# A change to a kernel

A Trainium2 kernel in Tile. Each change is traced through the code before it is run; then its result is given, and at the end why.

## The inputs

From the reference program:

~~~python
D_MODEL = 1024
BATCH = 1
SEQ = 2048
DEPTH = 1
DEC_BATCH = 8
DEC_SEQ = 8
PAST_LEN = 8192
PAGE_SIZE = 128
D_MIX = D_MODEL
SSD_HEADS = 8
SSD_HEAD_DIM = 64
SSD_WIDTH = SSD_HEADS * SSD_HEAD_DIM
SSD_GROUPS = 2
SSD_STATE = 64
SSD_CONV = 4
SSD_CONV_DIM = SSD_WIDTH + 2 * SSD_GROUPS * SSD_STATE
SSD_CHUNK = 128
GLA_HEADS = 4
GLA_DK = 32
GLA_DV = 64
GLA_WIDTH = GLA_HEADS * GLA_DV
GLA_RANK = 16
GLA_GATE_NORM = 16.0
GLA_CHUNK = 64
SWA_HEADS = 4
SWA_KV_HEADS = 2
SWA_HEAD_DIM = 64
SWA_WIDTH = SWA_HEADS * SWA_HEAD_DIM
SWA_REP = SWA_HEADS // SWA_KV_HEADS
WINDOW = 128
SWA_BUF = min(WINDOW, PAST_LEN)
REL_BUCKETS = 32
REL_MAX_DIST = 128
PLE_DIM = 256
EPS = 1e-6
IN_SIZES = (SSD_WIDTH, SSD_CONV_DIM, SSD_HEADS,
            GLA_HEADS * GLA_DK, GLA_HEADS * GLA_DK, GLA_WIDTH, GLA_WIDTH, GLA_RANK,
            SWA_WIDTH, SWA_KV_HEADS * SWA_HEAD_DIM, SWA_KV_HEADS * SWA_HEAD_DIM, SWA_WIDTH)
D_IN = sum(IN_SIZES)
kernel_name = 'hybrid_ssd_gla_swa_step'
~~~

The reference program's inputs, by name, type and shape:

~~~text
x_prompt: float32 [1, 2048, 1024]
x_sample: float32 [8, 8, 1024]
state_ssm: float32 [1, 8, 8, 64, 64]
state_conv: float32 [1, 8, 3, 768]
state_gla: float32 [1, 8, 4, 32, 64]
cache_swa_k: float32 [1, 8, 128, 2, 64]
cache_swa_v: float32 [1, 8, 128, 2, 64]
p_prompt: float32 [1, 1, 2048, 256]
p_sample: float32 [1, 8, 8, 256]
rel_bias: float32 [32, 4]
norm_w: float32 [1, 1024]
w_in: float32 [1, 1024, 2840]
conv_w: float32 [1, 4, 768]
conv_b: float32 [1, 768]
dt_bias: float32 [1, 8]
a_log: float32 [1, 8]
d_skip: float32 [1, 8]
ssd_norm_w: float32 [1, 512]
gla_w_gk: float32 [1, 16, 128]
gla_b_gk: float32 [1, 128]
gla_norm_w: float32 [1, 64]
q_norm_w: float32 [1, 64]
k_norm_w: float32 [1, 64]
attn_sinks: float32 [1, 4]
w_out: float32 [1, 1024, 1024]
w_pe: float32 [1, 256, 1024]
w_pg: float32 [1, 1024, 1024]
~~~

## The kernel

This version passes the check below. Parts that the changes do not touch are left out, as marked.

~~~python
from contextlib import ExitStack
from functools import partial
import concourse.bass as bass
import concourse.tile as tile
from concourse import mybir
from concourse._compat import with_exitstack
F32 = mybir.dt.float32
F32R = mybir.dt.float32r
I32 = mybir.dt.int32
BF16 = mybir.dt.bfloat16
AF = mybir.ActivationFunctionType
ALU = mybir.AluOpType
AX = mybir.AxisListType
PSUM = bass.MemoryType.PSUM
# ... lines 15 to 37 left out
class Phase:
    def __init__(self, name, boxes, plan):
        self.name, self.boxes, self.slots = name, boxes, {}
        self.plan = {k: p.split() for part in plan.split(";") for ks, p in [part.split(":")] for k in ks.split()}
    def tile(self, shape, dtype, tag=None, name=None, cap=0):
        key = tag or name
        places = self.plan[key]
        n = size = 1
        for d in shape[1:]:
            n *= int(d)
            size *= getattr(d, "cap", d)
        if dtype == BF16:
            n, size = n // 2, size // 2
        words = (max(size, cap) + 7) // 8 * 8
        s = self.slots.setdefault(key, [0, {}])
        i = s[0] % len(places)
        s[0] += 1
        if i not in s[1]:
            s[1][i] = (self.boxes[places[i]].take(self, words, F32R if dtype == F32R else F32, key), words)
        ap, room = s[1][i]
        assert words <= room, (key, words, room)
        ap = ap[0:shape[0], 0:n]
        if dtype == BF16:
            ap = ap.bitcast(dtype)
        if len(shape) > 2:
            names = "abcdef"[:len(shape) - 1]
            ap = ap.rearrange("p (%s) -> p %s" % (" ".join(names), " ".join(names)),
                              **{c: int(d) for c, d in zip(names[1:], shape[2:])})
        return ap
# ... lines 67 to 72 left out
class Order:
    def __init__(self):
        self.now, self.done, self.dense, self.chains = 0.0, {}, [], []
    def mark(self, key, lat=0.0):
        self.done[key] = self.now + lat
    def unit(self, cost, fn, *needs):
        self.dense.append((cost, fn, needs))
    def chain(self, gen, ready=0.0):
        self.chains.append([gen, ready, 0.0, ()])
# ... lines 82 to 94 left out
    def run(self):
        dense = self.dense[::-1]
# ... lines 97 to 112 left out
def hybrid_step(ctx: ExitStack, tc: tile.TileContext, I, C, O):
    nc = tc.nc
    od = Order()
    PE, V, A, G, SP = nc.tensor, nc.vector, nc.scalar, nc.gpsimd, nc.sync
    SEQ = I["x_prompt"].shape[1]
    NT = SEQ // 128
    NB = SEQ // 256
    SB = min(1, NB - 1)
# ... lines 121 to 135 left out
    const = ctx.enter_context(tc.tile_pool(name="const", bufs=1))
    wp = ctx.enter_context(tc.tile_pool(name="wp", bufs=3))
    stg = ctx.enter_context(tc.tile_pool(name="stg", bufs=2))
    up = ctx.enter_context(tc.tile_pool(name="up", bufs=2))
    wpB = ctx.enter_context(tc.tile_pool(name="wpB", bufs=2))
    room = ctx.enter_context(tc.tile_pool(name="room", bufs=1))
    boxes = {f"B{i}": Box(wpB, "w", 16384) for i in range(2)}
    for tag, size in (("Y0", 17920), ("Y1", 16384), ("Y2", 16384), ("X6", 8192), ("X7", 4096), ("X8", 4096), ("X9", 12288)):
        boxes[tag] = Box(room, tag, size)
# ... lines 145 to 149 left out
    psF = ctx.enter_context(tc.tile_pool(name="psF", bufs=2, space=PSUM))
    psT = ctx.enter_context(tc.tile_pool(name="psT", bufs=2, space=PSUM))
    psM = ctx.enter_context(tc.tile_pool(name="psM", bufs=3, space=PSUM))
    psU = ctx.enter_context(tc.tile_pool(name="psU", bufs=1, space=PSUM))
    def mps(shape, name):
        return psM.tile(shape, F32, tag="m", name=name)
    def cload(src, shape, name, dt=F32):
        t = const.tile(shape, dt, name=name)
        SP.dma_start(out=t, in_=src)
        return t
    def mm(out, lhsT, rhs, start=True, stop=True):
        PE.matmul(out, lhsT=lhsT, rhs=rhs, start=start, stop=stop)
    def tr(out, in_, idn):
        PE.transpose(out, in_, idn)
# ... lines 164 to 166 left out
    def split(src3, hi, lo, scale=1.0, raw=None, eng=V):
        nk, ncol = hi.shape[1], hi.shape[2]
        hk = max(1, 1024 // ncol) if raw is None else nk
        for k0 in range(0, nk, hk):
            k1 = min(nk, k0 + hk)
            if nk > hk or raw is None:
                raw = stg.tile([128, hk, ncol], F32, tag="raw", name="raw")
# ... lines 174 to 183 left out
        def f(k0, k1):
            return [(slice(0, 128), slice(d, d + n), slice(0, k1 - k0),
                     dram(w, k0 * 128 * ld + c, [[ld, 128], [128 * ld, k1 - k0], [1, n]])) for d, c, n in groups]
# ... lines 187 to 189 left out
    def wslot(src3, scale=1.0, pools=(wp, wp)):
        hi, lo = wide(pools[0]), wide(pools[1])
# ... lines 192 to 205 left out
    def dense(ps, pairs):
        n = len(pairs)
        for i, (lh, ll, rh, rl) in enumerate(pairs):
            mm(ps, lh, rh, i == 0, False)
            mm(ps, lh, rl, False, False)
            mm(ps, ll, rh, False, i == n - 1)
    def dense_F(ps, w, m, uh, ul):
        hi, lo = w
        s = slice(m * 128, m * 128 + 128)
        dense(ps, [(hi[:, k, s], lo[:, k, s], uh[:, k, :], ul[:, k, :]) for k in range(8)])
    def dense_T(ps, w, uh, ul, c0, rows):
        hi, lo = w
# ... lines 218 to 223 left out
        tt, c0, rows = tiles_of(b)[i]
        xt = g2.tile([128, 1024], F32, tag="xt", name="xt")
        SP.dma_start(out=xt[:rows], in_=x_s if tt == NT else x_p[128 * tt:128 * tt + 128])
# ... lines 227 to 231 left out
        A.activation(out=jk[:rows], in_=xt[:rows], func=AF.Square, scale=1.0 / 32.0, accum_out=ss[:rows])
        s2 = g2.tile([128, 1], F32, tag="s2", name="s2")
        G.tensor_scalar(out=s2[:rows], in0=ss[:rows], scalar1=EPS, scalar2=None, op0=ALU.add)
        rs = g2.tile([128, 1], F32, tag="rs", name="rs")
        G.tensor_tensor(out=rs[:rows], in0=s2[:rows], in1=mhalf[:rows, 0:1], op=ALU.pow)
        V.scalar_tensor_tensor(out=xt[:rows], in0=xt[:rows], scalar=rs[:rows, 0:1], in1=nwr[:rows],
                               op0=ALU.mult, op1=ALU.mult)
# ... lines 239 to 252 left out
                    pt = mps([128, 4, 128], "pt") if b == 0 else psU.tile([128, 4, 128], F32, tag="u", name="pt")
# ... lines 254 to 282 left out
    ident = const.tile([128, 128], F32, name="ident")
# ... lines 284 to 293 left out
    split(wsrc(w_in, D_IN, [(0, 2056, 16), (16, 1280, 8)]), wg_h[:, :, 256:280], wg_l[:, :, 256:280],
          raw=gk.tile([128, 8, 24], F32, name="raw24"))
    split(wsrc(w_in, D_IN, [(0, 1544, 256)]), wg_h[:, 0:4, 0:256], wg_l[:, 0:4, 0:256])
    load_x(0, 1)
    raw = stg.tile([128, 4, 256], F32, tag="raw", name="raw")
    for k, eng in ((4, G), (6, V)):
        split(wsrc(w_in[128 * k:128 * k + 256], D_IN, [(0, 1544, 256)]), wg_h[:, k:k + 2, 0:256], wg_l[:, k:k + 2, 0:256],
              raw=raw[:, k - 4:k - 2], eng=eng)
# ... lines 302 to 305 left out
    for k in range(0, 8, 2):
        split(wsrc(w_in[128 * k:128 * k + 256], D_IN, [(0, 1288, 256)]), w_qk[:, 0, k:k + 2], w_qk[:, 1, k:k + 2],
              raw=raw6[:, k:k + 2] if k < 6 else raw2, eng=(G, V)[k // 2 % 2])
# ... lines 309 to 313 left out
    SP.dma_start(out=wgk, in_=I["gla_w_gk"].rearrange("l r c -> (l r) c"))
    bgk = gk.tile([128, 1], F32, name="bgk")
    SP.dma_start(out=bgk, in_=dram(I["gla_b_gk"], 0, [[1, 128], [1, 1]]))
    gnw = gk.tile([128, 1], F32, name="gnw")
    for j in range(2):
        SP.dma_start(out=gnw[64 * j:64 * j + 64], in_=dram(I["gla_norm_w"], 0, [[1, 64], [1, 1]]))
    rmask = gk.tile([128, 320], F32, name="rmask")
    SP.dma_start(out=rmask, in_=C["rmask"])
    bd64 = gk.tile([128, 128], F32, name="bd64")
    SP.dma_start(out=bd64, in_=C["bd64"])
    sel8 = const.tile([64, 8], F32, name="sel8")
    SP.dma_start(out=sel8, in_=C["sel8"])
# ... lines 326 to 335 left out
    SP.dma_start(out=sg0, in_=dram(I["state_gla"], 0, [[64, 128], [128 * 64, 8], [1, 64]]))
# ... lines 337 to 339 left out
        SP.dma_start(out=relb, in_=I["rel_bias"])
        oneh = gk.tile([32, 384], F32, name="oneh")
        SP.dma_start(out=oneh, in_=C["onehot"])
        negm = gk.tile([128, 384], F32, name="negm")
        SP.dma_start(out=negm, in_=C["negmask"])
# ... lines 345 to 350 left out
        SP.dma_start(out=tv_d.rearrange("h p j -> p h j"), in_=tv)
# ... lines 352 to 358 left out
        A.activation(out=qs[b], in_=pq, func=AF.Copy, scale=float(32 ** -0.5))
# ... lines 360 to 369 left out
        tt, c0, rows = tiles_of(b)[i]
# ... lines 371 to 373 left out
        A.activation(out=vt[:rows], in_=pT[:rows, 0:256], func=AF.Copy)
        g = g2.tile([128, 16], F32, tag="gl", name="gl")
        V.tensor_copy(g[:rows], pT[:rows, 256:272])
        V.tensor_tensor(out=dt_all[:rows, tt, :], in0=pT[:rows, 272:280], in1=dtb[:rows], op=ALU.add)
# ... lines 378 to 383 left out
    def fcost(b):
        return 3.3 if b == SB else 2.62
# ... lines 386 to 397 left out
        for (tt, c0, rows), g in zip(tl, gl):
# ... lines 399 to 402 left out
        py = mps([128, n], "py")
        mm(py, wgk, glT)
        ab = g2.tile([128, n], F32, tag="ab", name="ab")
        A.activation(out=ab, in_=py, func=AF.Abs, bias=bgk[:, 0:1])
        g = g2.tile([128, n], F32, tag="g", name="g")
        V.tensor_scalar(out=g, in0=py, scalar1=bgk[:, 0:1], scalar2=0.0, op0=ALU.add, op1=ALU.min)
        A.activation(out=ab, in_=ab, func=AF.Exp, scale=-1.0)
        A.activation(out=ab, in_=ab, func=AF.Ln, bias=1.0)
        G.tensor_tensor(out=g, in0=g, in1=ab, op=ALU.subtract)
        bt = g2.tile([128, n], F32, tag="bt", name="bt")
        V.tensor_tensor_scan(out=bt, data0=rmask[:, :n], data1=g, initial=0.0, op0=ALU.mult, op1=ALU.add)
        eb = g2.tile([128, n], F32, tag="eb", name="eb")
        A.activation(out=eb, in_=bt, func=AF.Exp, scale=1.0 / 16.0)
        ke = g
        A.activation(out=ke, in_=bt, func=AF.Exp, scale=-1.0 / 16.0)
        kd = ab
        v3 = bt[:, 0:256].rearrange("p (c t) -> p c t", t=64)
        G.tensor_tensor(out=kd[:, 0:256].rearrange("p (c t) -> p c t", t=64),
                        in0=v3[:, :, 63:64].to_broadcast([128, 4, 64]), in1=v3, op=ALU.subtract)
# ... lines 422 to 425 left out
        A.activation(out=kd, in_=kd, func=AF.Exp, scale=1.0 / 16.0)
        V.tensor_tensor(out=kd, in0=kd, in1=k, op=ALU.mult)
        V.tensor_tensor(out=ke, in0=ke, in1=k, op=ALU.mult)
# ... lines 429 to 436 left out
    def gla_b(b):
# ... lines 438 to 443 left out
        for i, (tt, c0, rows) in enumerate(tl):
# ... lines 445 to 453 left out
        for i, (tt, c0, rows) in enumerate(tl):
# ... lines 455 to 486 left out
        po = mps([128, 2, 256], "po")
        halves = [(j, slice(64 * j, 64 * j + 64)) for j in range(2)]
# ... lines 489 to 497 left out
        if n > 256:
            yield 0.6, 0
            po = mps([128, 2, 64], "pos")
# ... lines 501 to 510 left out
        for po, c0, w in parts:
# ... lines 512 to 519 left out
        for tt, c0, rows in tl:
# ... lines 521 to 557 left out
        SP.dma_start(out=sink, in_=dram(I["attn_sinks"], 0, [[0, 128], [1, 4]]))
# ... lines 559 to 566 left out
        V.tensor_scalar(out=qnw, in0=qnw, scalar1=0.125, scalar2=None, op0=ALU.mult)
# ... lines 568 to 572 left out
        SP.dma_start(out=knr, in_=dram(I["k_norm_w"], 0, [[0, 128], [0, 2], [1, 64]]))
        smr = k1.tile([128, 4, 8], F32, name="smr")
        SP.dma_start(out=smr, in_=C["smr"])
# ... lines 576 to 582 left out
        tt, c0, rows = tiles_of(b)[i]
# ... lines 584 to 587 left out
        A.activation(out=sq[:rows].rearrange("p a d -> p (a d)"), in_=pT[:rows, 0:384], func=AF.Square, scale=0.125)
        ms = k2.tile([128, 6], F32, tag="ms", name="ms")
        V.tensor_reduce(out=ms[:rows], in_=sq[:rows], axis=AX.X, op=ALU.add)
        G.tensor_scalar(out=ms[:rows], in0=ms[:rows], scalar1=EPS, scalar2=None, op0=ALU.add)
        rs = k2.tile([128, 6], F32, tag="rs", name="rs")
        G.tensor_tensor(out=rs[:rows], in0=ms[:rows], in1=mhalf[:rows, 0:6], op=ALU.pow)
# ... lines 594 to 597 left out
        V.tensor_tensor(out=qk[:rows, 4:6], in0=pT[:rows, 256:384].rearrange("p (g d) -> p g d", g=2),
                        in1=bc(rs[:rows, 4:6], 2, 64), op=ALU.mult)
        vv = k0.tile([64, 128], F32, name="vvs") if tt == NT else k3.tile([128, 128], F32, tag="vv", name="vv")
        A.activation(out=vv[:rows], in_=pT[:rows, 384:512], func=AF.Copy)
# ... lines 602 to 624 left out
        for hi, lo, src_, w in ((qh, ql, pq[:, 0:2], "qnw"), (kh, kl, pq[:, 2], "knw")):
# ... lines 626 to 629 left out
    def softmax(L, mx, sk, parts, nh, K):
        nm = k2.tile([128, 4], F32, tag="nm", name="nm")
        V.tensor_scalar(out=nm[:, :nh], in0=mx[:, :nh], scalar1=-1.0, scalar2=None, op0=ALU.mult)
        es = k2.tile([128, 4], F32, tag="es", name="es")
        V.tensor_tensor(out=es[:, :nh], in0=sk, in1=mx[:, :nh], op=ALU.subtract)
        A.activation(out=es[:, :nh], in_=es[:, :nh], func=AF.Exp)
# ... lines 636 to 638 left out
        V.tensor_tensor(out=sm[:, :nh], in0=sm[:, :nh], in1=es[:, :nh], op=ALU.add)
        V.reciprocal(out=sm[:, :nh], in_=sm[:, :nh])
        for h in range(nh):
            V.tensor_scalar(out=L[:, h], in0=L[:, h], scalar1=sm[:, h:h + 1], scalar2=None, op0=ALU.mult)
    def swa_tile(tt):
# ... lines 644 to 650 left out
        mx = k2.tile([128, 4], F32, tag="mx", name="mx")
# ... lines 652 to 667 left out
            pt = mps([128, 4, 128], "ptp")
# ... lines 669 to 674 left out
        po = mps([128, 2, 128], "po")
# ... lines 676 to 679 left out
        A.activation(out=ys, in_=po, func=AF.Copy)
# ... lines 681 to 688 left out
    def swa_sample():
# ... lines 690 to 696 left out
        A.activation(out=qF, in_=pq[:, 0:2, 0:64], func=AF.Copy, scale=wc["qnw"][:, 0:1])
        kF = k0.tile([128, 64], F32, name="kFs")
        V.tensor_scalar(out=kF, in0=pq[:, 2, 0:64], scalar1=wc["knw"][:, 0:1], scalar2=None, op0=ALU.mult)
        vv = vvs[tt]
        kn = k0.tile([64, 2, 64], F32, tag="sq", cap=384, name="kns")
        V.tensor_tensor(out=kn, in0=qks[tt][0:64, 4:6], in1=wc["knr"][0:64], op=ALU.mult)
# ... lines 703 to 708 left out
        SP.dma_start(out=kc, in_=dram(I["cache_swa_k"], 0, [[128, 128], [128 * 128, 8], [1, 128]]))
# ... lines 710 to 728 left out
        mx = k0.tile([128, 4], F32, name="mxs")
# ... lines 730 to 754 left out
        po = mps([128, 8, 2, 8], "pos")
# ... lines 756 to 798 left out
    def qkv_units(b):
        for i, (tt, c0, rows) in enumerate(tiles_of(b)):
            s = place[tt]
            need = [("kF", tile_at[s - 2])] if s >= 2 else ["wqkv"]
# ... lines 803 to 816 left out
    def swa_tiles(odd):
        for tt in range(odd, NT, 2):
            yield from swa_tile(tt)
    od.chain(swa_tiles(0))
    od.chain(swa_tiles(1))
    od.chain(swa_sample())
    od.chain(every(swa_end))
    s0 = s1 = s2p = Phase("S", boxes, """ones dta acT tail dec cw cb_ dsk snw alog nea af ef xrs:Y0; halo:Y0 Y0; xr4 xr5:Y0; xr0:X7;
        xr1 xr2 xr3:X8; sones afs:Y0; xc:Y0 X9; par2 cdp decs:Y0; sst0 sst1 sst2 sst3 cio:Y1; S0s:Y1 Y1; ab:Y2 Y2; zs rr:Y2;
        ea xdt cbm:X6; xdl:X9; BT:X6 X9; th:X6 X7; S:X9 X9""")
    sc = {}
    def s_prelude():
        yield 1.5, 1.0, ("end", min(SB + 1, NB - 1))
        NH = (NT + 1) * 8
        NP = NT * 8
        ones = s1.tile([128, 128], F32, name="ones")
        G.memset(ones, 1.0)
        sones = s1.tile([64, 64], F32, name="sones")
        SP.dma_start(out=sones, in_=C["sones"])
        cw = s1.tile([128, 6, 4], F32, name="cw")
        for k in range(4):
# ... lines 838 to 845 stand in the diff
        snw = s1.tile([128, 4], F32, name="snw")
# ... lines 847 to 852 stand in the diff
        dtw = s1.tile([128, 4, NH], F32, tag="xrs", cap=544, name="dtw")
        ee, sx, s2_, ac = (dtw[:, i] for i in range(4))
        A.activation(out=ee, in_=dtf, func=AF.Abs)
        A.activation(out=ee, in_=ee, func=AF.Exp, scale=-1.0)
        V.tensor_scalar(out=sx, in0=ee, scalar1=2.0, scalar2=None, op0=ALU.add)
        V.reciprocal(out=sx, in_=sx)
        V.tensor_tensor(out=sx, in0=sx, in1=ee, op=ALU.mult)
        V.tensor_tensor(out=s2_, in0=sx, in1=sx, op=ALU.mult)
# ... lines 861 to 866 left out
        dta = s1.tile([128, NT + 1, 8], F32, name="dta")
        V.scalar_tensor_tensor(out=dta, in0=dt_all, scalar=-1.0, in1=bc(nea, 1, NT + 1), op0=ALU.mult, op1=ALU.mult)
        dtaf = dta.rearrange("p t h -> p (t h)")
        yield 0.8, 12.0
        acT = s1.tile([128, NT + 1, 8], F32, name="acT")
        tail = s1.tile([128, NT + 1, 8], F32, name="tail")
        dec = s1.tile([128, NT, 4], F32, name="dec")
        pc = mps([128, NP], "pc")
        mm(pc, tri, dtaf[:, 0:NP])
        V.tensor_copy(acT[:, 0:NT].rearrange("p t h -> p (t h)"), pc)
# ... lines 877 to 920 left out
    xrs, xcs, halos, zss, sst, pre = {}, {}, {}, {}, [], {}
# ... lines 922 to 924 left out
    def silu2(acc):
        th = s2p.tile([128, 2, Cols(acc.shape[2], 320)], F32, tag="th", name="th")
# ... lines 927 to 947 left out
    def u_x(b, m):
# ... lines 949 to 955 left out
        A.activation(out=xr[:, 3:259], in_=pf[:, 0:256], func=AF.Copy)
# ... lines 957 to 961 left out
        A.activation(out=xc[:, m], in_=pf, func=AF.Identity, scale=sc["cw"][:, m, 3:4], bias=sc["cb_"][:, m:m + 1])
# ... lines 963 to 967 left out
        if m == 5:
            if b == NB - 1:
                c_weights(0)
            silu2(xc[:, 4:6])
            od.mark(("bc", b), LAT["bc"])
        if m in (1, 3):
            silu2(xc[:, m - 1:m + 1])
        if m == 3:
            od.mark(("x", b), LAT["x"])
            if b == NB - 1:
                c_weights(1)
# ... lines 979 to 985 stand in the diff
        A.activation(out=th[:, 0], in_=pf, func=AF.Tanh)
        V.scalar_tensor_tensor(out=zss[b][:, m], in0=th[:, 0], scalar=1.0, in1=pf, op0=ALU.add, op1=ALU.mult)
        if m == 3:
            od.mark(("z", b), 0.8)
            used(2 * NB + b)
            if b == NB - 1:
                c_weights(2)
    def decays(tt, R):
        acT = sc["acT"]
        ab = s1.tile([128, 8, R], F32, tag="ab", cap=1024, name="ab")
        ea = s1.tile([128, 4, 128] if R == 128 else [128, 8, 64], F32, tag="ea", name="ea")
# ... lines 997 to 1004 left out
        G.tensor_tensor(out=ab[:R], in0=ab[:R], in1=bc(acT[:R, tt, :], 2, R), op=ALU.subtract)
# ... lines 1006 to 1126 left out
    def ssd():
# ... lines 1128 to 1146 left out
    def s_norm(b):
        n = ncols(b)
        yield 0, 0, ("z", b), *[("ch", t[0]) for t in tiles_of(b)]
        y, zs = xcs[b][:, 0:4], zss[b]
        V.tensor_tensor(out=y, in0=y, in1=zs, op=ALU.mult)
        A.activation(out=zs, in_=y, func=AF.Square)
        G.tensor_tensor(out=zs[:, 0:4:2], in0=zs[:, 0:4:2], in1=zs[:, 1:4:2], op=ALU.add)
        rr = s1.tile([128, 2, n], F32, tag="rr", name="rr")
        yield 0.9 if n == 256 else 1.1, LAT["y2"]
        for c0, w in [(0, 256)] + ([(256, 64)] if n > 256 else []):
            pn = mps([128, 2, w], "pn")
            mm(pn, sc["ones"], zs[:, 0:4:2, c0:c0 + w])
# ... lines 1159 to 1165 left out
        od.mark(("norm", b), 1.0)
    def conv_state():
        yield 0.33, 0, ("x", NB - 1), "ssd"
        cp_o = s1.tile([3, 6, 128], F32, tag="ab", name="cp_o")
        for q in range(2):
            if q:
                yield 0.33, 0.5
            pt = mps([3, 3, 128], "ptx")
            for j in range(3):
                tr(pt[:, j], halos[NB - 1][:, 3 * q + j], ident)
# ... lines 1176 to 1189 stand in the diff
    od.chain(conv_state())
    N = NT + 1
    wo = I["w_out"].rearrange("l k c -> (l k) c")
    wg_ = I["w_pg"].rearrange("l k c -> (l k) c")
    we = I["w_pe"].rearrange("l k c -> (l k) c")
    def rows(i):
        return 64 if i == NT else 128
    def tok(i, whole, last):
        return last if i == NT else whole[128 * i:128 * i + 128]
    def orows(k0, k1, c0, n):
        l = []
        kn = min(k1, 6) - k0
        if kn > 0:
            l.append((slice(0, 128), slice(0, kn), dram(wo, k0 * 128 * 1024 + c0, [[1024, 128], [128 * 1024, kn], [1, n]])))
        for k in range(max(k0, 6), k1):
            for g in range(2):
                l.append((slice(64 * g, 64 * g + 64), k - k0,
                          dram(wo, (768 + 128 * g + 64 * (k - 6)) * 1024 + c0, [[1024, 64], [1, n]])))
        return l
    def grows(k0, k1, c0, n):
        return [(slice(0, 128), slice(0, k1 - k0), dram(wg_, k0 * 128 * 1024 + c0, [[1024, 128], [128 * 1024, k1 - k0], [1, n]]))]
    quads = {"B11": (0, 0), "B12": (0, 512), "B21": (4, 0), "B22": (4, 512)}
    t_d = {(w, t): tc.dram_tile([128, 4, 512], F32, name=f"{w}{t}") for w in "og" for t in ("T1", "T2", "T3", "T4")}
    def t_sums():
        yield 0, 0, "wg", ("qk", 0)
        for w, wrows in (("o", orows), ("g", grows)):
            for k in range(4):
                for c in (0, 256):
                    q = stg.tile([128, 4, 256], F32, tag="raw", name="quads")
# ... lines 1219 to 1231 stand in the diff
    ws = {}
    def operand(w, key, pool):
        t = pool.tile([128, 8, 512], F32R, tag="w", name="w512")
        def src(k0, k1):
            if key[0] == "T":
                return [(slice(0, 128), slice(0, 512), slice(0, k1 - k0), t_d[w, key][:, k0:k1])]
            kq, cq = quads[key]
            return [(ps, slice(0, 512), ks, s) for ps, ks, s in (orows if w == "o" else grows)(kq + k0, kq + k1, cq, 512)]
        split(src, t[:, 0:4], t[:, 4:8])
# ... lines 1241 to 1289 stand in the diff
    def last_weights():
        yield 0, 0, ("norm", NB - 1), "ssd", "cstate"
        operand("o", "B21", ck)
        operand("o", "B22", ck)
    h_d = [tc.dram_tile([128, 1024], F32, name=f"hd{i}") for i in range(N)]
    pairs = [(2 * a, 2 * a + 1) for a in range(NT // 2)]
    PAIR = (("P1", "A11", "B11"), ("P6", "S2", "T2"), ("P7", "S3", "T3"), ("P5", "S1", "T1"), ("P4", "A22", "T4"),
            ("P2", "A12", "B21"), ("P3", "S4", "B22"))
    ONE = (("P1", "A11", "B11"), ("P6", "A11", "T2"), ("P2", "A12", "B21"), ("P3", "S4", "B22"))
    BANK = {"P1": "X", "P2": "X", "P6": "Y", "P7": "Z", "P4": "Z", "P5": "V", "P3": "V"}
    lo, hi = slice(0, 512), slice(512, 1024)
    class Square:
        def __init__(self, w, groups, sets):
            self.w, self.groups, self.sets = w, groups, sets
            self.mx, self.h, self.op, self.ps, self.pt, self.r = {}, {}, {}, {}, {}, {}
        def sample(self, g):
            return len(self.groups[g]) == 1
        def load_h(self, g):
# ... lines 1308 to 1316 stand in the diff
            R = src.shape[-1]
            t = ck.tile([128, 2, 4, 128], F32R, tag=key, name=key)
            A.activation(out=t[:, 0, :, :R], in_=src, func=AF.Copy)
            eng.tensor_tensor(out=t[:, 1, :, :R], in0=src, in1=t[:, 0, :, :R].bitcast(F32), op=ALU.subtract)
            self.op[g, key] = t
        def bank(self, name):
            pool, tag = (psF, "f") if name == "X" or (name == "Y" and self.w == "g") else (psT, "t") if self.w == "g" else (psM, "m")
            return pool.tile([128, 512], F32, tag=tag, name=f"p{name}{self.w}")
        def prods(self, g):
            return ONE if self.sample(g) else PAIR
        def product(self, g, n):
            R = rows(self.groups[g][0])
            p, akey, bkey = self.prods(g)[n]
            first = p in ("P1", "P6", "P7", "P5") or (self.sample(g) and p == "P3")
            if first:
                self.ps[BANK[p]] = self.bank(BANK[p])
            ps, a, b = self.ps[BANK[p]], self.op[g, akey], ws[self.w, bkey]
            for k in range(4):
                for i, (x, y) in enumerate(((0, 0), (0, 4), (1, 0))):
                    PE.matmul(ps[:R], lhsT=a[:, x, k, :R], rhs=b[:, y + k], start=first and k + i == 0, stop=k == 3 and i == 2,
                              skip_group_check=True)
            if p == "P6":
                self.u2 = (dk if self.w == "g" else ck).tile([128, 512], F32, tag="u2", name="u2")
                A.activation(out=self.u2[:R], in_=self.ps["X"][:R], func=AF.Copy)
                V.tensor_tensor(out=self.u2[:R], in0=self.u2[:R], in1=ps[:R], op=ALU.subtract if self.sample(g) else ALU.add)
    class Out(Square):
        def load_mx(self, g):
            if g >= len(self.groups):
                return
            mx = self.mx[g] = ck.tile([128, 2, 8, 128], F32, tag="mx", name="mx")
            for j, i in enumerate(self.groups[g]):
                SP.dma_start(out=mx[:, j, :, :rows(i)], in_=mix_d[i][:, :, :rows(i)])
        def prep(self, g, key):
            if g >= len(self.groups):
                return
            R = rows(self.groups[g][0])
            a = {f"A{j + 1}{q + 1}": self.mx[g][:, j, 4 * q:4 * q + 4, :R] for j in range(len(self.groups[g])) for q in range(2)}
            if self.sample(g):
                if key == "S4":
                    G.tensor_tensor(out=a["A11"], in0=a["A11"], in1=a["A12"], op=ALU.add)
                    self.halves(g, key, a["A11"])
                elif key in ("A11", "A12"):
                    self.halves(g, key, a[key])
                return
            E = V if g == 0 else G
            if key == "A11":
                self.halves(g, key, a["A11"])
            elif key == "S2":
                self.s1 = ck.tile([128, 4, 128], F32, tag="s1", name="s1")
                E.tensor_tensor(out=self.s1, in0=a["A21"], in1=a["A22"], op=ALU.add)
                E.tensor_tensor(out=a["A21"], in0=a["A11"], in1=a["A21"], op=ALU.subtract)
                E.tensor_tensor(out=a["A11"], in0=self.s1, in1=a["A11"], op=ALU.subtract)
                self.halves(g, key, a["A11"])
            elif key == "S3":
                self.halves(g, key, a["A21"])
            elif key == "S1":
                self.halves(g, key, self.s1)
            elif key in ("A22", "A12"):
                self.halves(g, key, a[key])
            else:
                G.tensor_tensor(out=a["A12"], in0=a["A12"], in1=a["A11"], op=ALU.subtract)
                self.halves(g, key, a["A12"])
        def unit(self, g, n):
            self.product(g, n)
            G_, one, ps = self.groups[g], self.sample(g), self.ps
            R, p = rows(G_[0]), self.prods(g)[n][0]
            h1, h2 = self.h.get(G_[0]), self.h.get(G_[-1])
            def add(h, cs, x, eng=V):
                eng.tensor_tensor(out=h[:R, cs], in0=x[:R], in1=h[:R, cs], op=ALU.add)
            if p == "P6":
                for h, cs in ((h1, hi),) if one else ((h2, hi), (h2, lo), (h1, hi)):
                    add(h, cs, self.u2, G)
            elif p in ("P7", "P5"):
                add(h2, hi, ps[BANK[p]])
            elif p == "P4":
                add(h2, lo, ps["Z"])
                SP.dma_start(out=h_d[G_[1]], in_=h2)
            elif p == "P2":
                add(h1, lo, ps["X"])
# ... lines 1396 to 1469 stand in the diff
            elif p == "P5":
                self.end(g, 1, hi, ps["V"], self.u3)
# ... lines 1472 to 1568 stand in the diff
        "p_prompt", "p_sample", "rel_bias", "norm_w", "w_in", "conv_w", "conv_b", "dt_bias", "a_log",
        "d_skip", "ssd_norm_w", "gla_w_gk", "gla_b_gk", "gla_norm_w", "q_norm_w", "k_norm_w",
        "attn_sinks", "w_out", "w_pe", "w_pg"]
def _outs(seq):
    return [("y_prompt", (1, seq, 1024)), ("y_sample", (8, 8, 1024)),
            ("ssm_prompt", (1, 1, 8, 64, 64)), ("conv_prompt", (1, 1, 3, 768)), ("gla_prompt", (1, 1, 4, 32, 64)),
            ("swa_k_prompt", (1, 1, 128, 2, 64)), ("swa_v_prompt", (1, 1, 128, 2, 64)),
            ("ssm_sample", (1, 8, 8, 64, 64)), ("conv_sample", (1, 8, 3, 768)), ("gla_sample", (1, 8, 4, 32, 64)),
            ("swa_k_sample", (1, 8, 128, 2, 64)), ("swa_v_sample", (1, 8, 128, 2, 64))]
# ... lines 1578 to 1614 left out
def kernel(**inputs):
# ... lines 1616 to 1622 left out
    for name in _INS:
        a = _np.ascontiguousarray(inputs[name])
        arrays[f"in_{name}_dram"] = a
        I[name] = nc.dram_tensor(f"in_{name}_dram", a.shape, _mybir.dt.from_np(a.dtype), kind="ExternalInput").ap()
# ... lines 1627 to 1636 left out
~~~

## The check

Each version is built for the chip and then run in the instruction-level simulator with its race detector on. The run must end, and the outputs must be finite and agree with the reference within bounds. A version can fail by a data race, a semaphore race, a deadlock, NaN or inf, wrong values, a read of memory that it has not written, or a refusal by the build. The simulator fills memory that was never written with NaN and refuses most reads of bytes that still belong to an earlier tile. Tile gives a tile its slot at its first write; tiles of one tag take their slots in the order in which the code first writes them, while other ready work may be reordered; a deadlock over slots is found when the kernel is built. The race detector takes semaphore waits and drains, with what follows from them, as order. Queue order serves between TensorE's matmuls and transposes, except in the row-tile case below; on another engine it does not order a compute instruction's write after an earlier compute instruction's read, whatever the distance. It also counts as data races, when nothing orders them, two engines on one PSUM bank and 32-partition quadrant, reads included; two matmuls from different row tiles of one tiling mode into one bank and quadrant; and two Pool instructions in which different Q7 cores both read or both write the same 16 partitions, the cores being counted from each operand's start partition. A wait on an engine's compute instruction covers its earlier compute instructions. Most reads of SBUF or PSUM bytes last written under another tensor's name are refused, padding included.

## Change 1, to the kernel above

~~~diff
--- before.py
+++ after.py
@@ -838,8 +838,6 @@
             SP.dma_start(out=cw[:, :, k], in_=dram(I["conv_w"], k * 768, [[1, 128], [128, 6], [1, 1]]))
         cb_ = s1.tile([128, 6], F32, name="cb_")
         SP.dma_start(out=cb_, in_=dram(I["conv_b"], 0, [[1, 128], [128, 6]]))
-        V.tensor_scalar(out=cw, in0=cw, scalar1=0.5, scalar2=None, op0=ALU.mult)
-        V.tensor_scalar(out=cb_, in0=cb_, scalar1=0.5, scalar2=None, op0=ALU.mult)
         dsk = s1.tile([128, 4], F32, name="dsk")
         for j in range(2):
             SP.dma_start(out=dsk[64 * j:64 * j + 64], in_=dram(I["d_skip"], j, [[0, 64], [2, 4]]))
@@ -847,6 +845,9 @@
         SP.dma_start(out=snw, in_=dram(I["ssd_norm_w"], 0, [[1, 128], [128, 4]]))
         alog = s1.tile([128, 8], F32, name="alog")
         SP.dma_start(out=alog, in_=dram(I["a_log"], 0, [[0, 128], [1, 8]]))
+        yield 0, 12.0
+        V.tensor_scalar(out=cw, in0=cw, scalar1=0.5, scalar2=None, op0=ALU.mult)
+        V.tensor_scalar(out=cb_, in0=cb_, scalar1=0.5, scalar2=None, op0=ALU.mult)
         nea = s1.tile([128, 8], F32, name="nea")
         A.activation(out=nea, in_=alog, func=AF.Exp)
         dtf = dt_all.rearrange("p t h -> p (t h)")
@@ -979,7 +980,8 @@
     def u_z(b, m):
         n = ncols(b)
         if m == 0:
-            zss[b] = s1.tile([128, 4, n], F32, tag="zs", name="zs")
+            own = b == NB - 1 and b > SB
+            zss[b] = s1.tile([128, 4, int(n) if own else n], F32, tag="cio" if own else "zs", name="zs")
         pf = psF.tile([128, n], F32, tag="f", name="pfz")
         dense_F(pf, w_nxt["z"], m, *us["S", b])
         th = s2p.tile([128, 2, n], F32, tag="th", name="th")
@@ -1176,14 +1178,23 @@
             V.tensor_copy(cp_o[:, 3 * q:3 * q + 3], pt)
         SP.dma_start(out=dram(O["conv_prompt"], 0, [[768, 3], [1, 768]]), in_=cp_o.rearrange("p m c -> p (m c)"))
         od.mark("cstate")
-    for b in range(NB):
+    def x_units(b):
         for i, m in enumerate((4, 5, 0, 1, 2, 3)):
             need = [("u", "S", b), "wx", "pre"] + ([("norm", b - 2)] if b >= 2 else [])
             if b == 0 and i >= 2:
                 need.append(("po", NT - 1))
+            if b == NB - 1:
+                need.append("sums")
             od.unit(fcost(b), partial(u_x, b, m), *need)
+    def z_units(b):
         for m in range(4):
-            od.unit(fcost(b), partial(u_z, b, m), "wz", *([("norm", b - 1)] if b >= 1 else []))
+            od.unit(fcost(b), partial(u_z, b, m), "wz", *([("norm", b - 1)] if 1 <= b < NB - 1 or b == 1 else []))
+    for b in range(NB):
+        x_units(b)
+        if b < NB - 2:
+            z_units(b)
+    for b in range(max(0, NB - 2), NB):
+        z_units(b)
     od.chain(s_prelude())
     od.chain(ssd())
     od.chain(every(s_norm))
@@ -1219,13 +1230,13 @@
                     for i, (kq, cq) in enumerate(quads.values()):
                         for ps, _, s in wrows(kq + k, kq + k + 1, cq + c, 256):
                             SP.dma_start(out=q[ps, i], in_=s)
-                    yield 0, 5.0
+                    yield 0, 7.0
                     t = stg.tile([128, 4, 256], F32, tag="raw", name="sums")
                     G.tensor_tensor(out=t[:, 0], in0=q[:, 1], in1=q[:, 0], op=ALU.subtract)
                     G.tensor_tensor(out=t[:, 1], in0=q[:, 3], in1=t[:, 0], op=ALU.subtract)
                     G.tensor_tensor(out=t[:, 2], in0=q[:, 3], in1=q[:, 1], op=ALU.subtract)
                     G.tensor_tensor(out=t[:, 3], in0=q[:, 2], in1=t[:, 1], op=ALU.subtract)
-                    yield 0, 5.0
+                    yield 0, 7.0
                     for i in range(4):
                         SP.dma_start(out=t_d[w, f"T{i + 1}"][:, k, c:c + 256], in_=t[:, i])
         od.mark("sums")
@@ -1241,49 +1252,33 @@
         ws[w, key] = t
         od.mark((w, key), 6.0)
     pk = Phase("P", boxes, "weh wel:Y1")
-    in_E = list(range(max(0, N - 5), N))
-    in_S = [i for i in range(N) if i not in in_E]
-    es = Phase("PS", boxes, "phl:uh0 uh0 uh0; p po:ul0 ul0 ul0")
-    ee = Phase("PE", boxes, "p:ul0 ul0 ul0 ul0 ul0; po:ul0 ul0")
-    ple_d = [tc.dram_tile([128, 1024], F32, name=f"pled{i}") for i in range(N)]
     ps_, phl, wes = {}, {}, []
     def e_weights():
-        yield 0, 0, ("ch", NT), ("norm", SB), "sums"
         weh = pk.tile([128, 2, 1024], F32R, name="weh")
         wel = pk.tile([128, 2, 1024], F32R, name="wel")
         for k in range(2):
             split(wsrc(we[128 * k:128 * k + 128], 1024, [(0, 0, 1024)]), weh[:, k:k + 1], wel[:, k:k + 1], scale=0.5)
         wes.extend((weh, wel))
-        od.mark("we", 6.0)
-    def load_p(i, k):
-        ps_[i] = k.tile([128, 256], F32, tag="p", name="p")
+    def load_p(i):
+        ps_[i] = dk.tile([128, 256], F32, tag="p", name="p")
         SP.dma_start(out=ps_[i][:rows(i)], in_=tok(i, p_p, p_s))
-    def turn_p(i, k):
+    def turn_p(i):
         R = rows(i)
-        t = (ck if k is ee else k).tile([128, 2, 2, 128], F32R, tag="phl", name="phl")
-        pt = psU.tile([128, 2, 128], F32, tag="u", name="ptp")
+        t = ck.tile([128, 2, 2, 128], F32R, tag="phl", name="phl")
+        pt = mps([128, 2, 128], "ptp")
         for j in range(2):
             tr(pt[:, j, :R], ps_[i][:R, 128 * j:128 * j + 128], ident[:R, :R])
         A.activation(out=t[:, 0, :, :R], in_=pt[:, :, :R], func=AF.Copy)
         V.tensor_tensor(out=t[:, 1, :, :R], in0=pt[:, :, :R], in1=t[:, 0, :, :R].bitcast(F32), op=ALU.subtract)
         phl[i] = t
-        od.mark(("p", i), 1.3)
-    def u_ple(i, k):
-        t, R = phl.pop(i), rows(i)
-        for j in range(2):
-            cs = slice(512 * j, 512 * j + 512)
-            pe = (psT if k is ee else psF).tile([128, 512], F32, tag="t" if k is ee else "f", name="peC")
-            dense(pe[:R], [(t[:, 0, kk, :R], t[:, 1, kk, :R], wes[0][:, kk, cs], wes[1][:, kk, cs]) for kk in range(2)])
-            o = k.tile([128, 512], F32, tag="po", name="ple_o")
-            if j:
-                V.tensor_copy(o[:R], pe[:R])
-            else:
-                A.activation(out=o[:R], in_=pe[:R], func=AF.Copy)
-            SP.dma_start(out=ple_d[i][:R, cs], in_=o[:R])
-        od.mark(("ple", i), 3.0)
+    def embed(i, cs):
+        R, t = rows(i), phl[i]
+        pe = psU.tile([128, 512], F32, tag="u", name="peC")
+        dense(pe[:R], [(t[:, 0, k, :R], t[:, 1, k, :R], wes[0][:, k, cs], wes[1][:, k, cs]) for k in range(2)])
+        return pe
     ck = Phase("C", boxes, """w:Y2 Y0; mx:ul1 ul0; s1:ul0; u2:ul1; A11 S2:uh1; S3 S1 A22:X9; A12 S4:uh0; hA:X6 X6; hB:X7 X8;
         phl:uh0 uh1""")
-    dk = Phase("D", boxes, "r1 r2 r3 r4 u3:ul1; ple0 ple1 u2:ul0; hC:Y1 Y1; th:Y1 Y1 Y1")
+    dk = Phase("D", boxes, "r1 r2 r3 r4 u3:ul1; th:ul0 ul0 ul0; u2:ul0; p:ul0 ul0")
     def c_weights(part):
         for key, pool in ((("B11", wpB),), (("T2", wp), ("T3", wp)), (("T1", wp), ("T4", wpB)))[part]:
             operand("o", key, pool)
@@ -1308,9 +1303,8 @@
             if g >= len(self.groups):
                 return
             tag = self.sets[g % len(self.sets)]
-            pool = dk if tag == "hC" else ck
             for i in self.groups[g]:
-                self.h[i] = pool.tile([128, 1024], F32, tag=tag, name="h")
+                self.h[i] = ck.tile([128, 1024], F32, tag=tag, name="h")
                 SP.dma_start(out=self.h[i][:rows(i)], in_=h_d[i][:rows(i)] if self.w == "g" else tok(i, x_p, x_s))
             od.mark((self.w, "h", g), 3.0)
         def halves(self, g, key, src, eng=V):
@@ -1396,74 +1390,89 @@
             elif p == "P3":
                 add(h1, hi, ps["V"])
                 SP.dma_start(out=h_d[G_[0]][:R], in_=h1[:R])
-            steps = ("h", "A11 S2", "S3 S1 A22", "A12 S4 mx") if one else ("h A11", "S2", "S3", "S1", "A22", "A12", "S4 mx")
-            if g == 0 and n == 0:
-                steps = ("A11",)
+            steps = ("h A11", "S2", "S3", "S1", "A22", "A12", "S4 mx")
+            if one:
+                steps = ("", "", "h", "S3 S1 A22 A12 S4 mx")
+            elif g == 0:
+                steps = ("A11", "", "", "", "", "A12", "S4 next")
             for key in steps[n].split():
                 if key == "h":
                     self.load_h(g + 1)
+                elif key == "next":
+                    self.prep(g + 2, "A11")
+                    self.prep(g + 2, "S2")
                 elif key == "mx":
                     self.load_mx(g + 2)
                 else:
                     self.prep(g + 1, key)
     class Gate(Square):
-        def turn(self, g):
+        def turn(self, g, part):
             if g >= len(self.groups):
                 return
-            G_, pt = self.groups[g], {}
-            if self.sample(g):
-                for q in range(2):
-                    p = psU.tile([128, 4, 128], F32, tag="u", name="pth") if q else mps([128, 4, 128], "pth")
-                    for k in range(4):
-                        tr(p[:, k, 0:64], self.h[NT][0:64, 512 * q + 128 * k:512 * q + 128 * k + 128], ident[0:64, 0:64])
-                    pt["A12" if q else "A11"] = p[:, :, 0:64]
+            G_, pt = self.groups[g], self.pt
+            def quarter(key, i, q, pool=None):
+                R = rows(G_[i])
+                p = mps([128, 4, 128], "pth") if pool is None else pool.tile([128, 4, 128], F32, tag="t", name="pth")
+                for k in range(4):
+                    tr(p[:, k, :R], self.h[G_[i]][:R, 512 * q + 128 * k:512 * q + 128 * k + 128], ident[:R, :R])
+                pt[key] = p[:, :, :R]
+            def raw(j):
+                return dk.tile([128, 4, 128], F32, tag=f"r{j}", name=f"r{j}")[:, :, :rows(G_[0])]
+            if part == 0:
+                if not self.sample(g):
+                    quarter("A21", 1, 0)
+                quarter("A11", 0, 0)
                 self.halves(g, "A11", pt["A11"])
-                self.r4 = dk.tile([128, 4, 128], F32, tag="r4", name="r4")[:, :, 0:64]
-                A.activation(out=self.r4, in_=pt["A12"], func=AF.Copy)
-                V.tensor_tensor(out=self.r4, in0=self.r4, in1=pt["A11"], op=ALU.add)
+                if self.sample(g):
+                    self.r2 = raw(2)
+                    A.activation(out=self.r2, in_=pt["A11"], func=AF.Copy)
+                    return
+                quarter("A22", 1, 1, psT if g == 0 else None)
+                r1, r2, r3 = (raw(j) for j in (1, 2, 3))
+                A.activation(out=r1, in_=pt["A21"], func=AF.Copy)
+                V.tensor_tensor(out=r3, in0=pt["A11"], in1=r1, op=ALU.subtract)
+                V.tensor_tensor(out=r1, in0=r1, in1=pt["A22"], op=ALU.add)
+                V.tensor_tensor(out=r2, in0=r1, in1=pt["A11"], op=ALU.subtract)
+                self.halves(g, "S2", r2)
+                self.halves(g, "A22", pt["A22"])
+                self.halves(g, "S3", r3, G)
+                self.halves(g, "S1", r1, G)
+                self.r2 = r2
+            elif part == 1:
+                quarter("A12", 0, 1)
+                r4 = self.r4 = raw(4)
+                V.tensor_tensor(out=r4, in0=pt["A12"], in1=self.r2, op=ALU.add if self.sample(g) else ALU.subtract)
+                self.halves(g, "A12", pt["A12"])
             else:
-                for key, i, q in (("A11", 0, 0), ("A21", 1, 0), ("A22", 1, 1), ("A12", 0, 1)):
-                    p = psU.tile([128, 4, 128], F32, tag="u", name="pth") if key == "A12" else mps([128, 4, 128], "pth")
-                    for k in range(4):
-                        tr(p[:, k], self.h[G_[i]][:, 512 * q + 128 * k:512 * q + 128 * k + 128], ident)
-                    pt[key] = p
-                r = [dk.tile([128, 4, 128], F32, tag=f"r{j}", name=f"r{j}") for j in (1, 2, 3, 4)]
-                self.halves(g, "A11", pt["A11"])
-                A.activation(out=r[0], in_=pt["A21"], func=AF.Copy)
-                V.tensor_tensor(out=r[2], in0=pt["A11"], in1=r[0], op=ALU.subtract)
-                V.tensor_tensor(out=r[0], in0=r[0], in1=pt["A22"], op=ALU.add)
-                V.tensor_tensor(out=r[1], in0=r[0], in1=pt["A11"], op=ALU.subtract)
-                self.halves(g, "S2", r[1])
-                V.tensor_tensor(out=r[3], in0=pt["A12"], in1=r[1], op=ALU.subtract)
-                self.halves(g, "A22", pt["A22"])
-                self.halves(g, "S3", r[2], G)
-                self.halves(g, "S1", r[0], G)
-                self.r4 = r[3]
-            self.pt[g] = pt
-            od.mark(("turn", g), 1.5)
-        def load_ple(self, g, j):
+                self.halves(g, "S4", self.r4, G)
+        def turn_p(self, g, j):
             if g < len(self.groups) and j < len(self.groups[g]):
-                i = self.groups[g][j]
-                self.ple[g, j] = dk.tile([128, 1024], F32, tag=f"ple{j}", name="ple")
-                SP.dma_start(out=self.ple[g, j][:rows(i)], in_=ple_d[i][:rows(i)])
-        ple = {}
+                turn_p(self.groups[g][j])
+        def load_p(self, g):
+            if g < len(self.groups):
+                for i in self.groups[g][::-1]:
+                    load_p(i)
         def end(self, g, j, cs, x, add=None, eng=G):
             i = self.groups[g][j]
-            h, ple, R = self.h[i], self.ple[g, j], rows(i)
+            h, R = self.h[i], rows(i)
+            pe = embed(i, cs)
             th = dk.tile([128, 512], F32, tag="th", name="th")[:R]
             x = x[:R]
             if add is not None:
                 V.tensor_tensor(out=th, in0=x, in1=add[:R], op=ALU.add)
                 x = th
             A.activation(out=th, in_=x, func=AF.Tanh, scale=0.5)
-            V.scalar_tensor_tensor(out=th, in0=th, scalar=1.0, in1=ple[:R, cs], op0=ALU.add, op1=ALU.mult)
+            V.scalar_tensor_tensor(out=th, in0=th, scalar=1.0, in1=pe[:R], op0=ALU.add, op1=ALU.mult)
             eng.tensor_tensor(out=h[:R, cs], in0=th, in1=h[:R, cs], op=ALU.add)
         def unit(self, g, n):
             self.product(g, n)
-            G_, ps, p = self.groups[g], self.ps, self.prods(g)[n][0]
+            G_, ps, p, one = self.groups[g], self.ps, self.prods(g)[n][0], self.sample(g)
             R, is_last = rows(G_[0]), g == len(self.groups) - 1
             if p == "P1":
                 self.load_h(g + 1)
+                self.load_p(g + 1)
+            elif p == "P6" and one:
+                self.turn(g + 1, 0)
             elif p == "P7":
                 self.u3 = dk.tile([128, 512], F32, tag="u3", name="u3")
                 V.tensor_tensor(out=self.u3, in0=ps["Z"], in1=self.u2, op=ALU.add)
@@ -1472,97 +1481,56 @@
             elif p == "P4":
                 self.end(g, 1, lo, ps["Z"], self.u2)
                 SP.dma_start(out=tok(G_[1], y_p, y_s), in_=self.h[G_[1]])
-                self.load_ple(g + 1, 1)
+                self.turn(g + 1, 0)
             elif p == "P2":
                 self.end(g, 0, lo, ps["X"])
-                if self.sample(g):
-                    self.load_ple(g + 1, 1)
-                self.last_ops(g + 1, "A12")
+                self.turn(g + 1, 1)
+                self.turn_p(g + 1, 1)
             elif p == "P3":
                 self.end(g, 0, hi, ps["V"], self.u2, V if is_last else G)
                 SP.dma_start(out=tok(G_[0], y_p, y_s), in_=self.h[G_[0]][:R])
-                self.last_ops(g + 1, "S4")
-                self.load_ple(g + 1, 0)
-        def last_ops(self, g, key):
-            if g < len(self.groups):
-                if key == "A12":
-                    self.halves(g, "A12", self.pt[g]["A12"])
-                else:
-                    self.halves(g, "S4", self.r4, V if self.sample(g) else G)
+                self.turn(g + 1, 2)
+                self.turn_p(g + 1, 0)
     co = Out("o", pairs[:1] + [(NT,)] + pairs[1:], ("hA", "hB"))
-    cg = Gate("g", pairs[:1] + [(NT,)] + pairs[1:], ("hB", "hC", "hA") if len(pairs) % 2 == 0 else ("hA", "hC", "hB"))
+    cg = Gate("g", pairs[:1] + [(NT,)] + pairs[1:], ("hB", "hA") if len(pairs) % 2 == 0 else ("hA", "hB"))
     late = [("B11", wpB), ("T2", wp), ("T3", wp), ("T1", wp), ("T4", wpB), ("B21", ck), ("B22", ck)]
-    def s_first():
-        for i in in_S[:3]:
-            load_p(i, es)
-        for i in in_S[:2]:
-            turn_p(i, es)
-    def s_unit(n):
-        u_ple(in_S[n], es)
-        if n + 3 < len(in_S):
-            load_p(in_S[n + 3], es)
-    def c_early():
+    def c_first():
         co.load_mx(0)
+        co.load_mx(1)
         co.prep(0, "A11")
-    def c_first():
-        co.load_mx(1)
         co.prep(0, "S2")
     def c_second():
         co.load_h(0)
         co.load_h(1)
         for key in ("S3", "S1", "A22", "A12", "S4"):
             co.prep(0, key)
-    od.unit(0.5, s_first, "we", ("U", 3 * NB - 2))
-    for n in range(len(in_S)):
-        if n and n + 1 < len(in_S):
-            od.unit(0.3, partial(turn_p, in_S[n + 1], es))
-        od.unit(2.8, partial(s_unit, n), ("p", in_S[n]))
-        if n == max(0, len(in_S) - 5):
-            od.unit(0, c_early, ("U", 3 * NB - 1))
-    od.unit(0, c_first)
+        co.load_mx(2)
     last = len(co.groups) - 1
-    for g in range(len(co.groups)):
-        n_ = len(co.prods(g))
-        for n in range(n_):
-            def f(g=g, n=n):
-                co.unit(g, n)
-                if g == last and n == 0:
-                    cg.load_h(0)
-                if g == last:
-                    operand("g", *late[n])
-                if g == last - 1 and n == 4:
-                    for i in in_E:
-                        load_p(i, ee)
-            od.unit(2.73, f, ("o", co.prods(g)[n][2]))
-            if g == 0 and n == 0:
-                od.unit(0, c_second, ("norm", NB - 1), "ssd", "cstate")
-            if g == last and n in (3, 5) and n // 4 < len(in_E):
-                od.unit(0.3, partial(turn_p, in_E[n // 4], ee))
-    def e_turn(n):
-        turn_p(in_E[n], ee)
-    def g_first():
-        cg.turn(0)
-        cg.last_ops(0, "A12")
-        cg.last_ops(0, "S4")
-    for n in range(len(in_E)):
-        od.unit(2.8, partial(u_ple, in_E[n], ee), ("p", in_E[n]))
-        if n == 0:
-            od.unit(1.8, g_first, ("g", "h", 0))
-        if 1 <= n and n + 1 < len(in_E):
-            od.unit(0.3, partial(e_turn, n + 1))
+    seq = [(0, n) for n in range(5)] + [(1, 0), (1, 1), (0, 5), (0, 6), (1, 2), (1, 3)]
+    seq += [(g, n) for g in range(2, last + 1) for n in range(7)]
+    assert last > 1
+    od.unit(0, c_first, ("U", 3 * NB - 1), ("norm", NB - 2))
+    def o_unit(g, n):
+        co.unit(g, n)
+        if (g, n) == (2, 0):
+            e_weights()
+        if g == last:
+            if n == 0:
+                cg.load_h(0)
+                cg.load_p(0)
+            operand("g", *late[n])
+            if n >= 4:
+                cg.turn(0, n - 4)
+            if n >= 5:
+                cg.turn_p(0, 6 - n)
+    for g, n in seq:
+        od.unit(2.73, partial(o_unit, g, n), ("o", co.prods(g)[n][2]))
+        if (g, n) == (0, 0):
+            od.unit(0, c_second, ("norm", NB - 1), "ssd", "cstate")
     for g in range(len(cg.groups)):
-        n_ = len(cg.prods(g))
-        for n in range(n_):
-            def f(g=g, n=n):
-                if g == 0 and n == 0:
-                    for j in (1, 0):
-                        cg.load_ple(0, j)
-                cg.unit(g, n)
-            od.unit(2.73, f, ("g", cg.prods(g)[n][2]))
-            if g + 1 < len(cg.groups) and n == (1 if cg.sample(g) else 4):
-                od.unit(1.8 if len(cg.groups[g + 1]) == 2 else 0.45, partial(cg.turn, g + 1), ("g", "h", g + 1))
+        for n in range(len(cg.prods(g))):
+            od.unit(3.5, partial(cg.unit, g, n), ("g", cg.prods(g)[n][2]))
     od.chain(t_sums())
-    od.chain(e_weights())
     od.chain(last_weights())
     od.run()
 _INS = ["x_prompt", "x_sample", "state_ssm", "state_conv", "state_gla", "cache_swa_k", "cache_swa_v",
~~~

### Trace

1. Hunks in order.
 - `cw`, `cb_` halvings move below the loads, after `yield 0, 12.0`.
 - `u_z`: the last `zss` takes tag `cio` (Y1) instead of `zs` (Y2).
 - Unit order becomes x0 z0 ... x5 z5 x6 x7 z6 z7; x7 also needs "sums"; z7 drops its "norm" need.
 - `t_sums` yields grow from 5.0 to 7.0.
 - The `es`/`ee` phases and `ple_d` go; `embed` uses psU; `dk` is laid out on ul0 and ul1.
 - `load_h` uses `ck` only.
 - `Out.unit` gets new step lists with "next".
 - `Gate` gets `turn` parts 0 to 2, with psM and psT tiles.
 - The tail gets `seq`, which interleaves groups 0 and 1 of `Out`.

2. Halvings. Is `cw` read by `u_x` before it is halved? Both remain in `s_prelude`, and u_x needs "pre"; the place where "pre" is marked is left out. The two instructions only follow their own DMAs later, and Tile orders those by data.

3. `zss` under `cio`. With SEQ 2048, NB = 8 and SB = 1, so `own` holds only for b = 7. The shape is [128, 4, 256], 1024 words. `Phase.tile` asserts `words <= room`, with room set by the first `cio` tile. That first tile's lines are left out, so this stays open and no verdict is drawn from it. On overlap of uses: Y1 is next taken by `weh`/`wel` inside `o_unit` (2,0). That is issued after `c_second`, which needs ("norm", 7), so the reader of `zss[7]` has been issued by then.

4. Order x6 x7 z6 z7. Two u tiles, S6 and S7, are live together; `up` has bufs=2. S7 follows S5, whose last use is z5, issued before x7. At x7, m = 3, `c_weights(1)` makes T2 and T3, which read `t_d`; the new need "sums" puts the writes earlier in the code. z6 no longer precedes x7, and its weights are a separate `w_nxt["z"]`. No fault is visible here.

5. Space on ul0, ul1, uh0 and uh1, in words.
 - C: ul1 holds mx 2·8·128 = 2048 plus u2 512, 2560 in all. ul0 holds mx 2048 plus s1 512, 2560. uh1 holds A11 1024, S2 1024, phl 512, 2560. uh0 is the same with A12 and S4.
 - D: ul1 holds r1 to r4 2048 plus u3 512, 2560. ul0 holds th 3·512, u2 512, p 2·256, 2560.
 All totals equal C's unchanged 2560, so D needs no more than the boxes already give.

6. Does D take ul0 while C still uses it? The first D tile is `cg.load_p(0)` at (last, 0). C's uses of ul0 are mx and s1, read by `prep(last, ...)`, which ends at (last-1, 6). ul1 is first taken at (last, 4) by `raw`; C's u2 was last read at (last, 1). The handover follows the last reads.

7. PSUM in the first `turn`. At (last, 4), P4, tag m holds V, opened by P5 and due for P3 at n = 6. Y and Z have been read. A21 and A11 take the two other slots; A22 goes to psT because g == 0. At n = 5, A12 needs a slot: A21's is free after `A.activation(out=r1, ...)`. Tile allocates from a free pool, so V need not be the slot waited for. psU has one buffer, and each `embed` tile is read by one V instruction with no later PE need.

8. V operands in `end`: `in0=th` is SBUF and `in1=pe[:R]` is PSUM, so one PSUM tensor input. In `turn`, r3, r1 and r4 each pair one PSUM input with an SBUF tile. The Trainium skill's PSUM page allows at most one PSUM tensor input per Vector instruction, and that holds here.

9. The interleaved `seq`. It begins (0,0) (0,1) (0,2) (0,3) (0,4) (1,0) (1,1) (0,5) (0,6) (1,2) (1,3). The operand slots first.
 - (0,0) runs `prep(1,"A11")` after P1 read group 0's A11.
 - (0,5) runs `prep(1,"A12")` after P2.
 - (0,6) runs `S4`, then "next": `prep(2,"A11")`, after (1,1) read the sample's A11.
 - mx of group 2 reuses ul1 from group 0, loaded in `c_second` after all `prep(0, ...)`.
 These are kept in order.

10. The PSUM banks under the same `seq`. `self.ps` is keyed by bank letter only: `self.ps[BANK[p]] = self.bank(BANK[p])` when `first`, and `ps = self.ps[BANK[p]]` otherwise. No hunk touches `product`. By hand:
 - (0,0) P1: first, ps["X"] = X0, 128 rows, start.
 - (0,1) P6: Y0; u2 = X0 + Y0.
 - (0,2) Z0; (0,3) V0; (0,4) P4 continues Z0.
 - (1,0) P1 of the sample: first, ps["X"] = X1, R = 64, start. X0 has no name any more.
 - (1,1) P6: Y1; u2 = X1 - Y1.
 - (0,5) P2 of group 0: `first` is false, BANK["P2"] is "X", so ps is X1, not X0.
 Is there a line that restores X0? `Out.unit` reads `ps["X"]` from the same dictionary: `add(h1, lo, ps["X"])`. None does.

11. What (0,5) then computes. Its matmuls have start=False and add A12·B21 of tile 0 onto X1. Rows 0 to 63 hold the sample's P1, so h1[0:64, 0:512] receives the sample's A11·B11 plus tile 0's A12·B21 where tile 0's own P1 belongs. Rows 64 to 127 were never started in X1: the sample's first matmul clears bits only on the quadrants it writes, so there the matmul adds to the old bits' data or overwrites. Either way X0's P1 is missing from all 128 rows.

12. The sample next. (1,2) P2 has `first` false and adds onto X1, which now also carries group 0's product; h of the sample gets `lo` wrong in its 64 rows. V is safe: (0,6) uses V0, and (1,3) opens a new V because P3 is `first` for the sample. h1 and the sample's h are stored to `h_d`, read by `Gate`, and reach `y_prompt` rows 0 to 127 and `y_sample`.

13. How it shows. Tile sees plain dependences on X1, so no race and no cycle arise; X0's slot is simply released after its read for u2. Rows 64 to 127 could instead be met as an accumulation onto bytes of an earlier psF tile, a read of another tile's data if the simulator counts the matmul's add as a read. What the add counts as is not shown. The operands and old sums are finite, so NaN is unlikely.

14. Weighing. The misplaced X accumulation is certain on every schedule. The forecast is that the run ends with finite but wrong `y_prompt` and `y_sample`; the rival is a refusal at the add onto rows 64 to 127 of X1. The unseen size of `cio` remains a smaller risk of a build refusal.

Verdict before the run: it gives wrong values (chance of passing: 4 in 100).

### Result

The version read memory that it had not written, or went out of bounds.

~~~text
RuntimeError: Attempt to read data for psum tensor pXo_9019 (id: 527) accessed memory that's potentially conflicting with
  - pfz_8823 (line 985, id: 520)
~~~

## Trying a fix

Steps 10, 11 and 13 found it: `pXo_9019` is likely the sample's X1, which unit (0,5) takes under `ps["X"]`, and `pfz_8823` of line 985 likely last wrote rows 64 to 127 of that psF slot. Each group needs its own bank names.

~~~diff
--- before.py
+++ after.py
@@ -1323,7 +1323,8 @@
             p, akey, bkey = self.prods(g)[n]
             first = p in ("P1", "P6", "P7", "P5") or (self.sample(g) and p == "P3")
+            banks = self.ps.setdefault(g, {})
             if first:
-                self.ps[BANK[p]] = self.bank(BANK[p])
-            ps, a, b = self.ps[BANK[p]], self.op[g, akey], ws[self.w, bkey]
+                banks[BANK[p]] = self.bank(BANK[p])
+            ps, a, b = banks[BANK[p]], self.op[g, akey], ws[self.w, bkey]
             for k in range(4):
                 for i, (x, y) in enumerate(((0, 0), (0, 4), (1, 0))):
@@ -1332,5 +1333,5 @@
             if p == "P6":
                 self.u2 = (dk if self.w == "g" else ck).tile([128, 512], F32, tag="u2", name="u2")
-                A.activation(out=self.u2[:R], in_=self.ps["X"][:R], func=AF.Copy)
+                A.activation(out=self.u2[:R], in_=banks["X"][:R], func=AF.Copy)
                 V.tensor_tensor(out=self.u2[:R], in0=self.u2[:R], in1=ps[:R], op=ALU.subtract if self.sample(g) else ALU.add)
     class Out(Square):
@@ -1373,5 +1374,5 @@
         def unit(self, g, n):
             self.product(g, n)
-            G_, one, ps = self.groups[g], self.sample(g), self.ps
+            G_, one, ps = self.groups[g], self.sample(g), self.ps[g]
             R, p = rows(G_[0]), self.prods(g)[n][0]
             h1, h2 = self.h.get(G_[0]), self.h.get(G_[-1])
@@ -1467,5 +1468,5 @@
         def unit(self, g, n):
             self.product(g, n)
-            G_, ps, p, one = self.groups[g], self.ps, self.prods(g)[n][0], self.sample(g)
+            G_, ps, p, one = self.groups[g], self.ps[g], self.prods(g)[n][0], self.sample(g)
             R, is_last = rows(G_[0]), g == len(self.groups) - 1
             if p == "P1":
~~~

Unit (0,5) now adds onto X0 and (1,2) onto X1. X0 and X1 live together and fill the two psF buffers; X2 at (2,0) follows the last read of X0. psM holds V0 with Y1, within three buffers. Operands and h tiles stay in order. What remains is a second fault behind the first, above all in `zss` under `cio`, whose other uses are left out. Chance of passing: 83 in 100.

The patched version passed the check.

The run bears out that a bank name per group closes the fault; the patched version was not run on a chip. The patch cures it: unit (0,5) adds onto group 0's own X and (1,2) onto the sample's. It adds no wait beyond what the tiles need and gives up no part of the change; the interleaved `seq` stays. The forecast's worry about `zss` under `cio` rested on left-out lines and did not come true. The groups of `Gate` are not interleaved, so the bank letter alone would have served them; but `product` is shared and now stores its tiles by group, so `Gate.unit` has to read `self.ps[g]` too.

## Why change 1 failed

The rule is the check's: most reads of bytes that still belong to an earlier tile are refused. The message does not say which instruction reads; likely it is the first accumulating matmul of P2, since by the time of `add(h1, lo, ps["X"])` P2's matmuls have written all 128 rows. Before the change each group ran all its products before the next group opened a bank, so the bank letter alone was enough.

A chip would be harmed: by the code, P2 lands on the sample's sum, and group 0's own P1 is missing from the `lo` half of h1. The Trainium skill's PSUM page adds that a matmul without `first_mm` accumulates or overwrites by the old bits, with no error.

The trace in hindsight. Steps 10 to 12 found the fault. Step 13 met the right symptom but left it open: "What the add counts as is not shown." Where the written-bit is set, an accumulation needs the old value, so there it is a read. Step 11 already had rows 64 to 127 unstarted in X1, and the check refuses such a read of an earlier tile's bytes; together these give the refusal before any value is compared. Step 14 ranked wrong values first although they can only show at the end of the run.

Step 12 holds: the sample's u2 at (1,1) was taken before X1 was spoiled, so of the sample's h only the `lo` half suffers through X. Step 6 is loose about mx: with nine groups the last mx lies on ul1, not ul0, though its last read, at (last-1, 6), still comes before `raw` at (last, 4).

To carry over. When units of two groups are interleaved, check each dictionary that carries a PSUM tile from one unit to the next for a key by group; if a smaller group's tile can be picked up, compare the rows it wrote with the rows read, since a read of a row that it did not write can be refused before any wrong value is seen.
